# A change to a kernel

A Trainium2 kernel in raw Bass. Each change is traced through the code before it is run; then its result is given, and at the end why.

## The inputs

From the reference program:

~~~python
D_MODEL = 1024
BATCH = 1
SEQ = 256
DEPTH = 1
GRID_W = 64
HEAD_DIM = 64
NA_HEADS = 8
NA_KH_MAX = 8
NA_KW = 16
NA_WIDTH = NA_HEADS * HEAD_DIM
SWA_Q_HEADS = 8
SWA_KV_HEADS = 2
SWA_WINDOW = 128
SWA_BLOCK = 128
SWA_Q_WIDTH = SWA_Q_HEADS * HEAD_DIM
SWA_KV_WIDTH = SWA_KV_HEADS * HEAD_DIM
ROPE_THETA = 500000.0
ROPE_DIM = HEAD_DIM // 4
D_FF = 4 * D_MODEL
IN_WIDTH = 3 * NA_WIDTH + SWA_Q_WIDTH + 2 * SWA_KV_WIDTH + 2 * D_MODEL
IN_SPLITS = [
    NA_WIDTH,
    2 * NA_WIDTH,
    3 * NA_WIDTH,
    3 * NA_WIDTH + SWA_Q_WIDTH,
    3 * NA_WIDTH + SWA_Q_WIDTH + SWA_KV_WIDTH,
    3 * NA_WIDTH + SWA_Q_WIDTH + 2 * SWA_KV_WIDTH,
    3 * NA_WIDTH + SWA_Q_WIDTH + 2 * SWA_KV_WIDTH + D_MODEL,
]
DEEPNORM_ALPHA = (2.0 * DEPTH) ** 0.25
DEEPNORM_BETA = (8.0 * DEPTH) ** -0.25
LN_EPS = 1e-5
MASK_VALUE = -1e30
DEPTH_2 = 2
N_A = DEPTH_2 // 2
N_B = DEPTH_2 - N_A
POOL_WINDOWS = (2, 4, 8, 16)
N_POOL_GROUPS = len(POOL_WINDOWS)
N_KV_HEADS = 4
WINDOW = 128
def setup_inputs(seed=0):
    out = dict(first_inputs(seed))
    for name, value in second_inputs(seed + 1).items():
        if name != "x":
            out[name + "_2"] = value
    return out
def setup_inputs(seed=0):
    import zlib
    import numpy as np
    out = dict(_drawn_inputs(seed))
    spreads = {}
    factors = {'b_in': 6.442,
     'na_rpb': 8.0,
     'swa_sink': 8.0,
     'w_branch_swa': 2.695,
     'b_ff1': 3.956,
     'sinks_2': 3.289,
     'ffn_conv_b_2': 3.724}
    for name, (base, spread) in spreads.items():
        noise = np.random.default_rng([zlib.crc32(name.encode()), seed]).standard_normal(out[name].shape)
        drawn = base * np.exp(spread * noise) if base else spread * noise
        out[name] = __import__('jax').numpy.asarray(drawn.astype(out[name].dtype))
    for name, factor in factors.items():
        out[name] = (out[name] * factor).astype(out[name].dtype)
    return out
~~~

## The kernel

This version passes the check below. Parts that the changes do not touch are left out, as marked.

~~~python
from contextlib import ExitStack
import numpy as np
import concourse.bass as bass
from concourse import mybir
F32 = mybir.dt.float32
F32R = mybir.dt.float32r
BF16 = mybir.dt.bfloat16
I32 = mybir.dt.int32
ALU = mybir.AluOpType
ACT = mybir.ActivationFunctionType
AX_X = mybir.AxisListType.X
P = 128
T = 256
TT = T // P
D = 1024
DC = D // P
HD = 64
# ... lines 18 to 33 left out
UNIT = 2048
UC = UNIT // DC
WIDE = UNIT // 2
RING = 3
U_QKV = 0
U_GATE = U_QKV + 9
# ... lines 40 to 79 left out
UP_INDEX = {n: q for q, n in enumerate(output_tile_units())}
# ... lines 81 to 104 left out
HALF = D // 2
# ... lines 106 to 109 left out
X_LN0, X_O1, X_MIXED, X_LN1, X_POOL, X_FFN0, X_KV, X_Q, X_O2, X_FFN1 = range(10)
# ... lines 111 to 146 left out
class Straight:
# ... lines 148 to 151 left out
    def up(self, q):
# ... lines 153 to 155 left out
class Looped:
# ... lines 157 to 162 left out
    def up(self, q):
# ... lines 164 to 166 left out
STRAIGHT = Straight()
GLU_ROUNDS = (PAIRS2 - 5) // 2
def build(nc, x, w_stream, params, consts, bands, rpb, positions, out):
    ctx = ExitStack()
    with ctx:
# ... lines 172 to 179 left out
        x_hi = [x_both[s][:, :, 0, :] for s in range(2)]
        x_lo = [x_both[s][:, :, 1, :] for s in range(2)]
# ... lines 182 to 186 left out
        ident = sb("ident", [P, P])
# ... lines 188 to 198 left out
        proj = sb("proj", [P, 18, T])
# ... lines 200 to 212 left out
        v_tok_swa = sb("v_tok_swa", [P, TT, P])
# ... lines 214 to 218 left out
        gates = sb("gates", [P, 2 * DC, T])
        scores = [sb(f"scores{s}", [P, 2 * T]) for s in range(2)]
        probs = [sb(f"probs{s}", [P, 2 * T]) for s in range(3)]
        probs_t = [sb(f"probs_t{s}", [P, 2 * T]) for s in range(2)]
# ... lines 223 to 231 left out
        gflat = gates[:, :, :].rearrange("p c n -> p (c n)")
        rows4 = gflat.rearrange("p (a n) -> p a n", a=4)
        row_0, row_a, row_b = rows4[:, 0:2, :], rows4[:, 0:4:3, :], rows4[:, 1:3, :]
        band = proj[:, DC + 2:16, :].rearrange("p c n -> p (c n)")[:, 0:len(POOL_WINDOWS) * BAND_W]
        x_tok = gates[:, 0:8, :].rearrange("p (t c) n -> p t (c n)", t=TT)
        xn_tok = gates[:, 8:16, :].rearrange("p (t c) n -> p t (c n)", t=TT)
        pos_i = probs[0][:, 0:T].bitcast(I32)
        tmp_rot = [gates[:, 12:14, :], gates[:, 14:16, :]]
        angle = [scores[0][:, 0:T], scores[0][:, T:2 * T], scores[1][:, 0:T], scores[1][:, T:2 * T]]
        v_tok2 = v_tok[:, :, 0:4 * HD]
        rotated = [proj[:, a:a + 2, :] for a in (2, 12, 14, 16, 12)]
        ups = ctx.enter_context(nc.psum_tensor("ups", [P, RING + 1, 2 * T], F32))
        up = [ups[:, b, :] for b in (0, 2, 3)]
# ... lines 245 to 250 stand in the diff
        turned_bank = [down[0], down[1], ups[:, 0, :], ups[:, 1, :], ups[:, 0, :]]
        wo_bank = [[ups[:, 2, :], ups[:, 1, :]], [ups[:, 3, :], ups[:, 0, :]]]
        far_hi = {U_WO + 2: x_both[X_Q % 2][:, 0:DC // 2, :, :].rearrange("p c s n -> p (c s n)")}
        far_lo = {U_WO + 2: x_both[X_Q % 2][:, DC // 2:DC, :, :].rearrange("p c s n -> p (c s n)")}
        slot_free = {U_WO + 2: U_WO, U_GLU1 + 1: U_WO}
        def hi_of(n):
# ... lines 257 to 262 stand in the diff
        def pool_chunks(buf, t, half):
            return buf[X_POOL % 2][:, 4 * half:4 * half + 4, t * P:(t + 1) * P]
        def diff_chunks(t, half):
            return diff[:, 4 * half:4 * half + 4, t * P:(t + 1) * P]
        def pool_count(t, half):
            return 2 * (2 * t + half) + 2
        value_bank = [up[U_VALUE % RING], up[(U_VALUE + 1) % RING]]
        wout_bank = [[down[0], down[1]], [up[2], up[0]]]
# ... lines 271 to 275 left out
        na_bank = [down[0], down[1], up[2], up[0]]
# ... lines 277 to 284 left out
        w_lo_ready = sem("w_lo_ready")
        unit_done = sem("unit_done")
        up_read = sem("up_read")
        x_hi_ready = sem("x_hi_ready")
        x_ready = sem("x_ready")
# ... lines 290 to 343 left out
        v_ready = sem("v_ready")
        s_done = sem("s_done")
        s_ready = sem("s_ready")
# ... lines 347 to 351 left out
        pt_ready = sem("pt_ready")
        o_done = sem("o_done")
# ... lines 354 to 378 left out
        def ccol(name, c=0, n=1):
            return con[:, CON[name] + c:CON[name] + c + n]
# ... lines 381 to 386 left out
        hi_count, at_ = {}, 0
# ... lines 388 to 409 left out
        def _(sp):
# ... lines 411 to 420 left out
            def load_unit(n):
                sp.wait_ge(w_lo_ready, n - RING + 1)
# ... lines 423 to 441 left out
            for swapped, first_after in STREAM_BREAKS:
                rounds = (swapped - first) // RING
                with sp.Fori(0, rounds) as i:
                    for k in range(RING):
                        s = (first + k) % RING
                        sp.wait_ge(w_lo_ready, first - RING + k + 1 + RING * i)
# ... lines 448 to 460 left out
        def _(pool):
# ... lines 462 to 465 left out
            g.memset(ident[:, :], 0.0).then_inc(ident_zero, 1)
# ... lines 467 to 522 left out
            def glu_products(rounds, base):
                def product(at, j, j0):
                    pool.wait_ge(gelu_ready, at.pair(j + 1))
                    pool.wait_ge(conv_ready, at.pair(j + 1))
                    if j > j0:
                        pool.wait_ge(mid_ready, PAIRS1 + at.pair(j))
                    g.tensor_tensor(glu_m, glu_g, glu_c[1], ALU.mult).then_inc(mid_f32, 1)
# ... lines 530 to 547 left out
        def _(act):
            chain = Chain(act, act_chain)
            a = nc.scalar
            def split(at, n):
# ... lines 552 to 557 left out
                a.activation(hi_of(n), w32[s][:, :], ACT.Copy).then_inc(w_hi_ready, 1)
            def next_split(at, n):
                if n + RING < N_UNITS:
                    split(at, n + RING)
            split(STRAIGHT, 0)
            act.wait_ge(par_landed, 16)
            for c in range(DC):
                if c % 2 == 0:
                    act.wait_ge(ln0_turned, c // 2 + 1)
                a.activation(x_hi[X_LN0 % 2][:, c, :], turned_chunk(c), ACT.Identity, bias=pcol("ln0_b", c),
                             scale=pcol("ln0_g", c)).then_inc(x_hi_ready, 1)
# ... lines 569 to 579 left out
            for n in range(U_QKV, U_GATE):
# ... lines 581 to 591 left out
                if n == U_VALUE + 1:
                    for t in range(TT):
                        a.activation(v_tok[:, t, :], value_bank[t][:, :], ACT.Copy).then_inc(up_read, 1)
                elif n != U_VALUE:
                    for t in range(2):
                        ins = a.activation(proj[:, 2 * n + t, :], up[n % RING][:, t * T:(t + 1) * T], ACT.Identity,
                                           bias=pcol("b_in", 2 * n + t))
                    ins.then_inc(up_read, 1)
                next_split(STRAIGHT, n)
            def exps(h, spans, sink):
                act.wait_ge(negmax_ready, h + 1)
                if h >= 3:
                    act.wait_ge(pt_done, h - 2)
                for t, (lo, hi) in enumerate(spans):
                    ins = a.activation(probs[h % 3][:, lo:hi], scores[h % 2][:, lo:hi], ACT.Exp,
                                       bias=small[:, 0, 2 * h + t:2 * h + t + 1],
                                       accum_out=small[:, 1, 2 * h + t:2 * h + t + 1])
                if sink is not None:
                    ins = a.activation(small[:, 2, 2 * h:2 * h + 2], small[:, 0, 2 * h:2 * h + 2], ACT.Exp, bias=sink)
# ... lines 611 to 651 stand in the diff
                if gr == 2:
                    next_split(STRAIGHT, U_BRANCH + 2)
                act.wait_ge(mixed_ready, gr + 1)
                a.activation(x_hi[X_MIXED % 2][:, 2 * gr:2 * gr + 2, :], raw[:, 2 * gr:2 * gr + 2, :], ACT.Copy,
                             scale=0.5).then_inc(x_hi_ready, 1)
            next_split(STRAIGHT, U_BRANCH + 3)
            act.wait_ge(mixed_ready, 4)
            load_rows(row_a, 1, row_a_landed)
# ... lines 660 to 662 left out
            for c in range(DC):
                if c % 2 == 0:
                    act.wait_ge(x_turned, 4 * TURN_LN1 + c // 2 + 1)
                a.activation(x_hi[X_LN1 % 2][:, c, :], turned_chunk(c), ACT.Identity, bias=pcol("ln1_b", c),
                             scale=pcol("ln1_g", c)).then_inc(x_hi_ready, 1)
            next_split(STRAIGHT, U_WOUT + 3)
            def relu_square(at, n, j):
# ... lines 670 to 676 left out
                ins.then_inc(up_read, 1)
                act.wait_ge(up_read, at.up(UP_INDEX[n] + 1))
                a.activation(mid_hi[j % 3], relu_v, ACT.Square).then_inc(mid_hi_ready, 1)
            def joint_relu_square(at, n, j):
# ... lines 681 to 687 left out
                a.activation(mid_hi[j % 3], relu_v, ACT.Copy).then_inc(mid_hi_ready, 1)
# ... lines 689 to 700 left out
            act.wait_ge(x_ready, DC * X_LN1 + DC)
# ... lines 702 to 722 left out
            def pool_upper(t, half):
                act.wait_ge(diff_done, 2 * t + half + 1)
                a.activation(pool_chunks(x_hi, t, half), diff_chunks(t, half), ACT.Copy).then_inc(x_hi_ready, 2)
            for t in range(TT):
# ... lines 727 to 729 left out
                if t == 0:
# ... lines 731 to 733 left out
                    a.activation(part, part, ACT.Copy, scale=stat[:, MIXPRE0, 2:3]).then_inc(band_scaled, 1)
# ... lines 735 to 748 left out
            def fill(k_post, k_pre, name, which):
# ... lines 750 to 753 left out
                for c in range(DC):
                    if c % 2 == 0:
                        act.wait_ge(x_turned, 4 * TURN[k_post] + c // 2 + 1)
                    a.activation(x_hi[which % 2][:, c, :], turned_chunk(c), ACT.Copy, scale=pcol(name, c))\
                        .then_inc(x_hi_ready, 1)
# ... lines 759 to 771 left out
            def glu_pair(at, base, layer, j):
# ... lines 773 to 778 left out
                for kind in range(2):
                    if joint(j):
                        act.wait_ge(unit_done, at.unit(units[kind] + 1))
                        a.activation(pair_view(probs[kind][:, :]), glu_halves(kind)[1], ACT.Copy).then_inc(low_copied, 1)
# ... lines 783 to 786 left out
                    act.wait_ge(up_read, at.up(UP_INDEX[units[kind]] + 1))
                    if layer or j:
                        act.wait_ge(mid_f32, at.pair(first + j))
                    for t in range(2):
                        col = 16 * at.pair(j) + 8 * kind + 4 * t
# ... lines 792 to 803 left out
                a.activation(mid_hi[2 if ends else j % 2][:, :, :], glu_m, ACT.Copy).then_inc(mid_hi_ready, 1)
# ... lines 805 to 828 left out
            for c in range(DC):
                if c % 4 == 0:
                    act.wait_ge(x_turned, 4 * TURN[FFNPOST0] + c // 2 + 2)
                a.activation(x_hi[X_KV % 2][:, c, P:T], turned_token(c, 1), ACT.Copy, scale=pcol("kv_g", c))\
                    .then_inc(x_hi_ready, 1)
# ... lines 834 to 837 left out
            for c in range(DC):
                if c % 4 == 0:
                    act.wait_ge(x_ready, DC * X_KV + c + 4)
                a.activation(pair_view(x_hi[X_Q % 2][:, c, :]), turned_tokens(c), ACT.Copy, scale=pcol("mix_pre1", c))\
                    .then_inc(x_hi_ready, 1)
# ... lines 843 to 903 left out
        def _(pe):
            m = nc.tensor.matmul
            def product(out_ap, w_cols, slot, xh, xl, first, last):
                m(out_ap, w_hi[slot][:, w_cols:w_cols + P], xl, start=first, stop=False, skip_group_check=True)
                m(out_ap, w_hi[slot][:, w_cols:w_cols + P], xh, start=False, stop=False, skip_group_check=True)
                return m(out_ap, w_lo[slot][:, w_cols:w_cols + P], xh, start=False, stop=last, skip_group_check=True)
# ... lines 910 to 917 left out
            def tile(at, n, t, fill, chunks_from=None):
                s = n % RING
                if t == 0:
                    pe.wait_ge(w_lo_ready, at.unit(n + 1))
                    if reads_before(n):
                        pe.wait_ge(up_read, at.up(reads_before(n)))
                for c in range(DC):
                    if chunks_from is not None and t == 0:
                        pe.wait_ge(x_ready, chunks_from + c + 1)
                    ins = product(up[s][:, t * T:(t + 1) * T], c * UC + t * P, s, x_hi[fill % 2][:, c, :],
                                  x_lo[fill % 2][:, c, :], c == 0, c == DC - 1)
                if t == 1:
                    ins.then_inc(unit_done, 1)
            def first_unit(n, fill, low="with", ahead_of_low=None, second_halves=None):
                s = n % RING
                pe.wait_ge(*((w_lo_ready, n + 1) if low == "with" else (w_hi_ready, n + 1)))
                if reads_before(n):
                    pe.wait_ge(up_read, reads_before(n))
# ... lines 936 to 940 left out
                for c in range(DC):
                    if c % 2 == 0 or fill != X_MIXED:
                        pe.wait_ge(x_hi_ready, hi_ready(fill, c))
# ... lines 944 to 948 left out
                if low == "second":
                    pe.wait_ge(w_lo_ready, n + 1)
                    for c in range(DC):
                        term(lo_of(n), x_hi[fill % 2], c, False, False)
                for c in range(DC):
                    pe.wait_ge(x_ready, DC * fill + c + 1)
# ... lines 955 to 957 left out
                if low == "last":
                    pe.wait_ge(w_lo_ready, n + 1)
# ... lines 960 to 962 left out
            def joint_tile(bank, s, t, fill):
                for c in range(0, DC, 2):
                    cols = [slice(k * UC + t * P, k * UC + (t + 1) * P) for k in (c, c + 1)]
                    for k, w in zip((c, c + 1), cols):
                        m(bank, w_hi[s][:, w], x_both[fill % 2][:, k, :, :], start=(k == 0), stop=False,
                          skip_group_check=True)
# ... lines 969 to 972 left out
            def glu_tile(at, n, t, fill, kind, joint):
                s = n % RING
                if t == 0:
                    pe.wait_ge(w_lo_ready, at.unit(n + 1))
                    if reads_before(n):
                        pe.wait_ge(up_read, at.up(reads_before(n)))
                bank = glu_bank(kind, t)
# ... lines 980 to 987 left out
            def joint_unit(at, n, fill):
                s = n % RING
                pe.wait_ge(w_lo_ready, at.unit(n + 1))
                pe.wait_ge(up_read, at.up(reads_before(n)))
# ... lines 992 to 997 left out
            def first_glu_units(base, fill, k_pre, k_post):
                pe.wait_ge(w_hi_ready, base + 2)
                for n in (base, base + 1):
                    if reads_before(n):
                        pe.wait_ge(up_read, reads_before(n))
# ... lines 1003 to 1007 left out
                for c in range(DC):
                    pe.wait_ge(x_hi_ready, hi_ready(fill, c))
# ... lines 1010 to 1013 left out
                pe.wait_ge(w_lo_ready, base + 1)
                for c in range(DC):
                    term(0, lo_of(base), x_hi[fill % 2], c, False, False)
                for c in range(DC):
                    pe.wait_ge(x_ready, DC * fill + c + 1)
# ... lines 1019 to 1023 left out
                pe.wait_ge(w_lo_ready, base + 2)
# ... lines 1025 to 1030 left out
            def last_sums(n, pairs):
                for t in range(TT):
                    for k, (slot, ready) in enumerate(pairs):
# ... lines 1034 to 1036 left out
                        for qs in (((0, 1),) if t == 0 else ((0,), (1,))):
                            whole = [(q, c, slice(c * D + q * HALF, c * D + (q + 1) * HALF)) for q in qs for c in range(2)]
                            for q, c, w in whole:
                                m(down[2 * t + q][:, :], mid_lo[slot][:, c, ts], w_hi[sl][:, w], start=False, stop=False,
                                  skip_group_check=True)
                                m(down[2 * t + q][:, :], mid_hi[slot][:, c, ts], w_hi[sl][:, w], start=False, stop=False,
                                  skip_group_check=True)
                            pe.wait_ge(w_lo_ready, n + k + 1)
# ... lines 1045 to 1051 left out
            def last_sums_by_bank(n, pairs):
                for t in range(TT):
                    for q in range(2):
                        for k, (slot, ready) in enumerate(pairs):
                            sl, ts = (n + k) % RING, slice(t * P, (t + 1) * P)
                            pe.wait_ge(mid_ready, ready)
                            pe.wait_ge(w_lo_ready, n + k + 1)
# ... lines 1059 to 1066 left out
            def sum_unit(at, n, j, slots, first):
                s = n % RING
                pe.wait_ge(w_lo_ready, at.unit(n + 1))
# ... lines 1070 to 1111 left out
            for t in range(TT):
                for c in range(DC):
                    if t and c in (0, 2):
                        pe.wait_ge(xn_part, c // 2 + 1)
                    elif c == 4 * t:
                        pe.wait_ge(xn_ready, t + 1)
                    ins = nc.tensor.transpose(down[c // 2][:, (c % 2) * T + t * P:(c % 2) * T + (t + 1) * P],
                                              xn_tok[:, t, c * P:(c + 1) * P], ident[:, :])
                    if t and c % 2:
# ... lines 1121 to 1127 stand in the diff
                if n == U_VALUE:
                    pe.wait_ge(up_read, reads_before(U_VALUE + 1))
                    pe.wait_ge(x_ready, DC)
                for t in range(TT):
                    for c in range(4):
                        x = 4 * (n - U_VALUE) + c
                        ins = wide_product(value_bank[t][:, :], x_hi[X_LN0 % 2][:, x, t * P:(t + 1) * P],
                                           x_lo[X_LN0 % 2][:, x, t * P:(t + 1) * P], w_hi[s][:, :], w_lo[s][:, :], x)
                ins.then_inc(unit_done, 1)
            def partners1(first, bank):
                pe.wait_ge(up_read, first // 2 + 1)
                pe.wait_ge(con_landed, 16)
                for tl in range(2):
                    ins = m(bank[:, tl * T:(tl + 1) * T], ccol("perm1", 0, P), proj[:, first + tl, :], start=(tl == 0),
# ... lines 1142 to 1149 left out
            def low_weights(n, c, stop):
                pe.wait_ge(w_lo_ready, n + 1)
                return chunk_term(n, lo_of(n), x_hi, c, False, stop)
            def low_operand(n, c, stop):
                pe.wait_ge(x_ready, DC * X_LN0 + c + 1)
# ... lines 1155 to 1157 left out
            for c in range(DC):
                pe.wait_ge(x_hi_ready, hi_ready(X_LN0, c))
# ... lines 1160 to 1178 left out
            nc.tensor.transpose(aux[:, 0:P], vec_cols[:, :], ident[:, :]).then_inc(vec_turned, 1)
            for n in range(U_QKV + 2, U_GATE):
                if n in (U_VALUE, U_VALUE + 1):
                    value_unit(n)
                    continue
                tile(STRAIGHT, n, 0, X_LN0)
                if n == U_QKV + 7:
                    partners1(12, down[0])
                if n == U_QKV + 8:
# ... lines 1188 to 1199 stand in the diff
            def turn(h, plan):
                pe.wait_ge(pn_ready, h + 1)
                if h >= 1:
                    pe.wait_ge(pt_ready, h)
                for src, dst in plan:
                    ins = nc.tensor.transpose(down[2][:, dst:dst + P], probs[h % 3][:, src:src + P], ident[:, :])
# ... lines 1206 to 1219 stand in the diff
            full = [(0, 0, T), (T, 1, T)]
            full_turn = [(t * T + kc * P, kc * T + t * P) for kc in range(TT) for t in range(TT)]
            full_attend = [(kc, kc * T, T, 0) for kc in range(TT)]
            def score1(h):
                if h == 0:
                    pe.wait_ge(rot_read, 2)
                if h == 8:
                    pe.wait_ge(rot_ready, 3)
                if h < 8:
                    score_pair(h, h // 2, 4 + h // 2, full)
                else:
                    score_pair(h, 12 + (h - 8) // 2, 16, full)
            def attend1(h):
                if h == 0:
                    pe.wait_ge(up_read, UP_INDEX[U_VALUE + 1] + 1)
                    pe.wait_ge(v_ready, 1)
                    pe.wait_ge(rot_read, 3)
                def v(half, kc):
                    if h < 8:
                        return v_tok[:, kc, (h + half) * HD:(h + half + 1) * HD]
                    return v_tok_swa[:, kc, half * HD:(half + 1) * HD]
                attend_pair(h, h // 2, X_O1, v, full_attend)
            def branch_tile(q, o):
                n = U_BRANCH + q
                swa, half = q // 2, q % 2
                if o == 0:
                    pe.wait_ge(w_lo_ready, n + 1)
                    pe.wait_ge(x_ready, DC * X_O1 + 4 * swa + 4)
                bank = (na_bank, swa_bank)[swa][2 * half + o // 2]
                for c in range(4):
                    ins = product(bank[:, (o % 2) * T:(o % 2 + 1) * T], c * 512 + o * P, n % RING,
                                  x_hi[X_O1 % 2][:, 4 * swa + c, :], x_lo[X_O1 % 2][:, 4 * swa + c, :],
# ... lines 1252 to 1285 stand in the diff
                    branch_tile(q, o)
            xm_hi, xm_lo = x_hi[X_MIXED % 2], x_lo[X_MIXED % 2]
            def wout_tile(n, t):
                s, (part, q) = n % RING, divmod(n - U_WOUT, 2)
                pe.wait_ge(w_lo_ready, n + 1)
                for c in range(4 * part, 4 * part + 4):
                    pe.wait_ge(x_ready, DC * X_MIXED + c + 1)
# ... lines 1293 to 1347 left out
            pe.wait_ge(up_read, UP_INDEX[U_GLU0])
            def pooled(t):
                pe.wait_ge(band_scaled, t + 1)
                if t:
                    pe.wait_ge(x_ready, DC * X_POOL + pool_count(0, 1))
# ... lines 1353 to 1363 left out
            def pool_part(gr, t, lower):
                out_ap = down[2 * t + gr // 2][:, (gr % 2) * UC:(gr % 2 + 1) * UC]
                if lower:
                    pe.wait_ge(x_ready, DC * X_POOL + pool_count(t, gr // 2))
                else:
                    pe.wait_ge(x_hi_ready, hi_count[X_POOL] + pool_count(t, gr // 2))
                for c in range(2):
                    x, w = 2 * gr + c, slice(gr * 512 + c * UC, gr * 512 + (c + 1) * UC)
                    high, low = x_hi[X_POOL % 2][:, x, t * P:(t + 1) * P], x_lo[X_POOL % 2][:, x, t * P:(t + 1) * P]
                    if lower:
                        ins = m(out_ap, low, w_hi[n % RING][:, w], start=False, stop=(c == 1), skip_group_check=True)
                    else:
                        m(out_ap, high, w_hi[n % RING][:, w], start=(c == 0 and gr % 2 == 0), stop=False,
                          skip_group_check=True)
# ... lines 1378 to 1380 left out
            pe.wait_ge(w_lo_ready, n + 1)
# ... lines 1382 to 1439 left out
            pe.wait_ge(w_lo_ready, U_KV + 1)
            pe.wait_ge(up_read, UP_INDEX[U_GLU1])
# ... lines 1442 to 1446 left out
            for c in range(DC):
                pe.wait_ge(x_hi_ready, hi_ready(X_KV, c))
                kv_upper(1, c)
            for part in range(2):
                for t in range(TT):
                    for c in range(4 * part, 4 * part + 4):
                        pe.wait_ge(*((x_ready, DC * X_KV + c + 1) if t else (kv_lo_ready, c + 1)))
# ... lines 1454 to 1456 left out
            pe.wait_ge(w_lo_ready, U_KV + 2)
# ... lines 1458 to 1497 left out
            for c in range(DC):
                pe.wait_ge(x_ready, DC * X_Q + c + 1)
                for t in range(TT):
                    query_term(U_Q, t, c, x_lo, hi_of)
            pe.wait_ge(w_lo_ready, U_Q + 1)
# ... lines 1503 to 1512 left out
            def score2(h):
# ... lines 1514 to 1519 left out
                for k, (col, t, keys) in enumerate(causal):
                    for half in range(2):
                        rows_ = slice(half * HD, (half + 1) * HD)
# ... lines 1523 to 1531 left out
            def out_chunk(q, c, t):
                n = U_WO + c // 4 * 2 + q
                pe.wait_ge(w_lo_ready, n + 1)
                pe.wait_ge(*((qk_ready, 5) if q else (qk_read, 5)))
                pe.wait_ge(x_ready, DC * X_O2 + c + 1)
# ... lines 1537 to 1547 left out
            def wide_queries(t, first, last):
                n = U_Q + 2 + first // 4
                pe.wait_ge(w_lo_ready, n + 1)
# ... lines 1551 to 1593 left out
        def _(dve):
            v = nc.vector
            chain = Chain(dve, dve_chain)
            def split(at, n):
                s = n % RING
                dve.wait_ge(w_hi_ready, at.unit(n + 1))
                v.tensor_tensor(lo_of(n), w32[s][:, :], hi_of(n).bitcast(F32), ALU.subtract).then_inc(w_lo_ready, 1)
            def next_split(at, n):
                if n + RING < N_UNITS:
                    split(at, n + RING)
# ... lines 1604 to 1620 left out
            def lower_affine(name, which):
                before = {X_LN0: 0, X_LN1: DC}[which]
                for c in range(0, DC, 2):
                    dve.wait_ge(x_hi_ready, hi_ready(which, c + 1))
                    for k in (c, c + 1):
                        v.scalar_tensor_tensor(out=h_feat[:, k, :], in0=turned_chunk(k), scalar=pcol(name + "_g", k),
                                               in1=x_hi[which % 2][:, k, :].bitcast(F32), op0=ALU.mult,
                                               op1=ALU.subtract).then_inc(h_ready, 1)
                    for k in (c, c + 1):
                        dve.wait_ge(h_ready, before + k + 1)
                        v.tensor_scalar(x_lo[which % 2][:, k, :], h_feat[:, k, :], pcol(name + "_b", k), None, ALU.add)\
                            .then_inc(x_ready, 1)
# ... lines 1633 to 1653 left out
                v.tensor_scalar(neg_sink1[:, :], pcol("sink1", 0, HEADS_SWA), -1.0, None, ALU.mult)
                v.tensor_scalar(neg_sink2[:, :], pcol("sink2", 0, HEADS_2), -1.0, None, ALU.mult).then_inc(small_ready, 1)
            def rotate(r, bank, tiles, count, cos, sin):
                dve.wait_ge(rot_done, r)
                src = bank[:, 0:count * T].rearrange("p (t n) -> p t n", t=count)
                t_ = tmp_rot[r % 2][:, 0:count, :]
                v.tensor_tensor(t_, src, sin.unsqueeze(1).to_broadcast([P, count, T]), ALU.mult).then_inc(rot_read, 1)
                chain.link(v.tensor_tensor(proj[:, tiles:tiles + count, :], proj[:, tiles:tiles + count, :],
                                           cos.unsqueeze(1).to_broadcast([P, count, T]), ALU.mult))
                dve.wait_ge(rot_read, r)
                v.tensor_tensor(proj[:, tiles:tiles + count, :], proj[:, tiles:tiles + count, :], t_, ALU.add)\
                    .then_inc(rot_ready, 1)
# ... lines 1666 to 1671 left out
            for n in range(U_QKV, U_GATE - 1):
# ... lines 1673 to 1677 left out
                if n == U_QKV + 1:
                    dve.wait_ge(vec_turned, 1)
                    v.tensor_copy(vec_rows[:, :], aux[:, 0:P]).then_inc(vec_copied, 1)
                if n == U_QKV + 2:
                    dve.wait_ge(const_ready, 1)
                    v.tensor_copy(ident_bf[:, :], ident[:, :])
                    v.tensor_copy(mask2_bf[:, :], ccol("mask2", 0, P + T)).then_inc(mask_ready, 1)
                    dve.wait_ge(trig_ready, 2)
                    v.tensor_scalar(sin2[:, :], sin2[:, :], ccol("sign2"), None, ALU.mult).then_inc(sin_signed, 1)
                if n in (U_QKV + 4, U_QKV + 5):
                    first_base(n - U_QKV - 4)
                if n == U_QKV + 6:
                    rotate(1, down[0], 12, 2, ccol("cos1", 0, T), ccol("sin1", 0, T))
            def scores_out(h, bias, spans, neg_sink, width):
# ... lines 1692 to 1698 stand in the diff
                    .then_inc(s_ready, 1)
                dve.wait_ge(s_ready, h + 1)
                if width == 2 * T:
                    ins = v.tensor_reduce(small[:, 0, 2 * h:2 * h + 2], dst, AX_X, ALU.max, negate=True)
                else:
                    for t, (lo, hi) in enumerate(spans):
                        ins = v.tensor_reduce(small[:, 0, 2 * h + t:2 * h + t + 1], scores[h % 2][:, lo:hi], AX_X,
                                              ALU.max, negate=True)
# ... lines 1707 to 1709 left out
                                          ALU.min)
                ins.then_inc(negmax_ready, 1)
            def denominators(h, with_sink):
                dve.wait_ge(p_ready, h + 1)
                src = small[:, 1, 2 * h:2 * h + 2]
                if with_sink:
                    chain.link(v.tensor_tensor(small[:, 3, 2 * h:2 * h + 2], src, small[:, 2, 2 * h:2 * h + 2], ALU.add))
# ... lines 1717 to 1731 stand in the diff
                if h == 0:
                    dve.wait_ge(bias_ready, 1)
                    dve.wait_ge(small_ready, 1)
                if h < 8:
                    scores_out(h, shifted(region, REGION, h * BIAS_W), spans1, None, 2 * T)
                else:
                    scores_out(h, shifted(con, N_CON, CON["swa_mask"]), spans1, neg_sink1[:, h - 8:h - 7], 2 * T)
            scores1(0)
# ... lines 1740 to 1762 stand in the diff
                dve.wait_ge(unit_done, U_BRANCH + half + 1)
                for gr in range(2 * half, 2 * half + 2):
                    ins = v.scalar_tensor_tensor(out=na_part[gr], in0=gates[:, 2 * gr:2 * gr + 2, :], scalar=1.0,
                                                 in1=pair_view(na_bank[gr][:, :]), op0=ALU.add, op1=ALU.mult)
                chain.link(ins)
            def mixed(half):
                dve.wait_ge(unit_done, U_BRANCH + 2 + half + 1)
                for gr in range(2 * half, 2 * half + 2):
                    chain.link(v.scalar_tensor_tensor(out=raw[:, 2 * gr:2 * gr + 2, :],
                                                      in0=gates[:, DC + 2 * gr:DC + 2 * gr + 2, :], scalar=1.0,
# ... lines 1773 to 1775 left out
                for gr in range(2 * half, 2 * half + 2):
                    dve.wait_ge(x_hi_ready, hi_count[X_MIXED] + gr + 1)
                    v.scalar_tensor_tensor(out=x_lo[X_MIXED % 2][:, 2 * gr:2 * gr + 2, :],
                                           in0=raw[:, 2 * gr:2 * gr + 2, :], scalar=0.5,
                                           in1=x_hi[X_MIXED % 2][:, 2 * gr:2 * gr + 2, :].bitcast(F32),
                                           op0=ALU.mult, op1=ALU.subtract).then_inc(x_ready, 2)
# ... lines 1782 to 1789 left out
            def rows_out(k):
                dve.wait_ge(rows_done, ROWS.index(k) + 1)
                v.tensor_copy(rows[:, 0:T], down[0][:, 0:T]).then_inc(rows_ready, 1)
# ... lines 1793 to 1802 left out
            def lower(fills):
                for name, which in fills:
                    for c in range(DC):
                        dve.wait_ge(x_hi_ready, hi_count[which] + (c | 1) + 1)
                        v.scalar_tensor_tensor(out=x_lo[which % 2][:, c, :], in0=turned_chunk(c), scalar=pcol(name, c),
                                               in1=x_hi[which % 2][:, c, :].bitcast(F32), op0=ALU.mult,
                                               op1=ALU.subtract).then_inc(x_ready, 1)
# ... lines 1810 to 1850 left out
            def joint_relu_square(at, n, j):
                s = j % 3
                dve.wait_ge(low_copied, at.pair(j - 1))
                v.tensor_tensor(ff_sum, glu_halves(0)[0], pair_view(probs[0][:, :]), ALU.add).then_inc(up_read, 1)
                dve.wait_ge(up_read, at.up(UP_INDEX[n] + 1))
# ... lines 1856 to 1904 left out
            for t in range(TT):
# ... lines 1906 to 1914 left out
                for q in range(2):
                    v.scalar_tensor_tensor(out=tok(s_tok, t, q), in0=tok(s_tok, t, q), scalar=moments[:, t, 0:1],
                                           in1=row_half(row_b, 0, q), op0=ALU.subtract, op1=ALU.mult).then_inc(centred, 1)
# ... lines 1918 to 1922 left out
            def pool_lower(t, half):
                dve.wait_ge(x_hi_ready, hi_count[X_POOL] + pool_count(t, half))
                v.tensor_tensor(pool_chunks(x_lo, t, half), diff_chunks(t, half), pool_chunks(x_hi, t, half).bitcast(F32),
                                ALU.subtract).then_inc(x_ready, 2)
# ... lines 1927 to 1935 left out
            def add_half(k, t, q, pieces=1):
                dve.wait_ge(post_gained, 4 * POST.index(k) + 2 * t + q + 1)
                dve.wait_ge(rstd_ready, ROOT[k, t] + 1)
                width = HALF // pieces
# ... lines 1940 to 1947 left out
            def gain_half(k, banks, row, t, q):
# ... lines 1949 to 1951 left out
                v.tensor_tensor(tok(s_tok, t, q), banks[t][q][:, :], row_half(*row, q), ALU.mult).then_inc(post_gained, 1)
# ... lines 1953 to 1987 left out
            def glu_pair(at, base, layer, j, k_pre):
# ... lines 1989 to 1991 left out
                for kind in range(2):
# ... lines 1993 to 2007 left out
                    for tap in (1, 0):
                        for t in range(2):
                            col = 16 * at.pair(j) + 8 * kind + 4 * t
# ... lines 2011 to 2070 left out
            def rotate_tokens(i, src, t0, tiles, heads):
# ... lines 2072 to 2076 left out
                dst = rotated[i].rearrange("p a n -> p (a n)").rearrange("p (t n) -> p t n", **shape)
# ... lines 2078 to 2168 left out
    for half in range(2):
# ... lines 2170 to 2211 left out
    half = HD // 8
# ... lines 2213 to 2259 left out
~~~

## The check

Each version is built for the chip and then run in the instruction-level simulator with its race detector on. The run must end, and the outputs must be finite and agree with the reference within bounds. A version can fail by a data race, a semaphore race, a deadlock, NaN or inf, wrong values, a read of memory that it has not written, or a refusal by the build. The simulator fills memory that was never written with NaN and refuses most reads of bytes that still belong to an earlier tile.

## Change 1, to the kernel above

~~~diff
--- before.py
+++ after.py
@@ -245,6 +245,10 @@
         aux = ups[:, 1, :]
         downs = ctx.enter_context(nc.psum_tensor("downs", [P, 4, 2 * T], F32))
         down = [downs[:, b, :] for b in (0, 2, 1, 3)]
+        score_bank = [down[0], down[1], up[2], aux]
+        gate_bank = [up[0], up[1]]
+        probs_t1 = [probs_t[0][:, :], probs_t[1][:, :], *[proj[:, a:a + 2, :].rearrange("p a n -> p (a n)") for a in (8, 10)]]
+        ROUNDS_A = 4
         kv_bank = [ups[:, 2, :], ups[:, 3, :]]
         query_bank = [ups[:, 0, :], ups[:, 1, :]]
         wide_bank = [ups[:, 2, :], ups[:, 3, :]]
@@ -257,6 +261,8 @@
             return far_hi[n] if n in far_hi else w_hi[n % RING][:, :]
         def lo_of(n):
             return far_lo[n] if n in far_lo else w_lo[n % RING][:, :]
+        def attended(chunk):
+            return down[3][:, chunk % 2 * T:(chunk % 2 + 1) * T]
         def wide(w, c):
             return w.rearrange("p (h c n) -> p h c n", h=2, c=4)[:, :, c % 4, :]
         diff = ups[:, :, :].rearrange("p b (c n) -> p (b c) n", c=2)
@@ -611,41 +617,57 @@
                 ins.then_inc(p_ready, 1)
             def probs_out(h, width):
                 act.wait_ge(pt_done, h + 1)
-                if h >= 2:
+                if h >= 16:
                     act.wait_ge(o_done, h - 1)
-                a.activation(probs_t[h % 2][:, 0:width], down[2][:, 0:width], ACT.Copy).then_inc(pt_ready, 1)
+                elif h >= 4:
+                    act.wait_ge(o_done, h - 3)
+                dst = probs_t1[h % 4] if h < 16 else probs_t[h % 2]
+                a.activation(dst[:, 0:width], down[2][:, 0:width], ACT.Copy).then_inc(pt_ready, 1)
             def attention_out(h, fill, chunk):
-                act.wait_ge(o_done, h + 1)
-                bank = down[3] if fill == X_O2 else (down[3], aux)[chunk % 2]
+                act.wait_ge(o_done, h + 1 if fill == X_O2 else 4 * (chunk // 2) + 4)
+                src = down[3][:, 0:T] if fill == X_O2 else attended(chunk)
                 if fill == X_O1 and chunk < HEADS_NA // 2:
-                    ins = a.activation(x_hi[fill % 2][:, chunk, :], bank[:, 0:T], ACT.Identity,
+                    ins = a.activation(x_hi[fill % 2][:, chunk, :], src, ACT.Identity,
                                        bias=pcol("b_in", 2 * U_VALUE + chunk))
                 else:
-                    ins = a.activation(x_hi[fill % 2][:, chunk, :], bank[:, 0:T], ACT.Copy)
+                    ins = a.activation(x_hi[fill % 2][:, chunk, :], src, ACT.Copy)
                 ins.then_inc(x_hi_ready, 1)
             def sink1(h):
                 return None if h < 8 else pcol("sink1", h - 8)
             spans1 = [(0, T), (T, 2 * T)]
-            exps(0, spans1, None)
-            exps(1, spans1, None)
-            for p in range(8):
-                probs_out(2 * p, 2 * T)
-                for h in (2 * p + 2, 2 * p + 3):
-                    if h < 16:
-                        exps(h, spans1, sink1(h))
-                probs_out(2 * p + 1, 2 * T)
-                n = U_GATE + p
-                act.wait_ge(unit_done, n + 1)
-                if p == 0:
+            def gate(k):
+                act.wait_ge(unit_done, U_GATE + k + 1)
+                if k == 0:
                     act.wait_ge(small_ready, 1)
                     act.wait_ge(base_ready, 1)
                 for t in range(2):
-                    c = 2 * p + t
-                    ins = a.activation(gates[:, c, :], up[n % RING][:, t * T:(t + 1) * T], ACT.Tanh,
+                    c = 2 * k + t
+                    ins = a.activation(gates[:, c, :], gate_bank[k % 2][:, t * T:(t + 1) * T], ACT.Tanh,
                                        bias=half_gate_bias[:, c:c + 1], scale=0.5)
                 ins.then_inc(up_read, 1)
-                next_split(STRAIGHT, n)
-                attention_out(2 * p + 1, X_O1, p)
+                next_split(STRAIGHT, U_GATE + k)
+            for h in range(3):
+                exps(h, spans1, None)
+            for r in range(ROUNDS_A):
+                h = 4 * r
+                gate(2 * r)
+                if r:
+                    attention_out(h - 3, X_O1, 2 * r - 2)
+                    attention_out(h - 1, X_O1, 2 * r - 1)
+                probs_out(h, 2 * T)
+                exps(h + 3, spans1, sink1(h + 3))
+                probs_out(h + 1, 2 * T)
+                if r + 1 < ROUNDS_A:
+                    exps(h + 4, spans1, sink1(h + 4))
+                probs_out(h + 2, 2 * T)
+                if r + 1 < ROUNDS_A:
+                    exps(h + 5, spans1, sink1(h + 5))
+                gate(2 * r + 1)
+                probs_out(h + 3, 2 * T)
+                if r + 1 < ROUNDS_A:
+                    exps(h + 6, spans1, sink1(h + 6))
+            attention_out(13, X_O1, 6)
+            attention_out(15, X_O1, 7)
             next_split(STRAIGHT, U_BRANCH)
             next_split(STRAIGHT, U_BRANCH + 1)
             for gr in range(4):
@@ -1121,7 +1143,15 @@
                         ins.then_inc(ln0_turned, 1)
             keep_busy_early(3)
             def gate_tile(k):
-                tile(STRAIGHT, U_GATE + k // 2, k % 2, X_LN0)
+                n, t = U_GATE + k // 2, k % 2
+                if t == 0:
+                    pe.wait_ge(w_lo_ready, n + 1)
+                    pe.wait_ge(up_read, UP_INDEX[n - 2 if n - 2 >= U_GATE else n - RING] + 1)
+                for c in range(DC):
+                    ins = product(gate_bank[k // 2 % 2][:, t * T:(t + 1) * T], c * UC + t * P, n % RING,
+                                  x_hi[X_LN0 % 2][:, c, :], x_lo[X_LN0 % 2][:, c, :], c == 0, c == DC - 1)
+                if t == 1:
+                    ins.then_inc(unit_done, 1)
             def value_unit(n):
                 s = n % RING
                 pe.wait_ge(w_lo_ready, n + 1)
@@ -1188,12 +1218,12 @@
                     partners1(14, down[1])
                 tile(STRAIGHT, n, 1, X_LN0)
             def score_pair(h, q_tile, k_tile, plan):
-                if h >= 2:
-                    pe.wait_ge(s_ready, h)
+                if h >= 4:
+                    pe.wait_ge(s_ready, h - 2)
                 for k, (col, t, keys) in enumerate(plan):
                     for half in range(2):
                         rows_ = slice(half * HD, (half + 1) * HD)
-                        ins = m(down[half][:, col:col + keys], proj[rows_, q_tile, t * P:(t + 1) * P],
+                        ins = m(score_bank[h % 4 + half][:, col:col + keys], proj[rows_, q_tile, t * P:(t + 1) * P],
                                 proj[rows_, k_tile, 0:keys], start=(k == 0), stop=True, skip_group_check=True)
                         if k == len(plan) - 1:
                             ins.then_inc(s_done, 1)
@@ -1206,14 +1236,15 @@
                 ins.then_inc(pt_done, 1)
             def attend_pair(h, chunk, fill, v, plan):
                 pe.wait_ge(pt_ready, h + 2)
-                banks = (down[3],) if fill == X_O2 else (down[3], aux)
-                if chunk >= len(banks):
-                    pe.wait_ge(x_ready, DC * fill + chunk - len(banks) + 1)
-                bank = banks[chunk % len(banks)]
+                read = chunk if fill == X_O2 else chunk // 2 * 2
+                if read:
+                    pe.wait_ge(x_ready, DC * fill + read)
+                bank = down[3][:, 0:T] if fill == X_O2 else attended(chunk)
+                turned = probs_t if fill == X_O2 else probs_t1[h % 4:h % 4 + 2]
                 for k, (kc, src, width, q0) in enumerate(plan):
                     for half in range(2):
                         ins = m(bank[half * HD:(half + 1) * HD, q0:q0 + width], v(half, kc),
-                                probs_t[half][:, src:src + width], start=(k == 0), stop=(k == len(plan) - 1),
+                                turned[half][:, src:src + width], start=(k == 0), stop=(k == len(plan) - 1),
                                 skip_group_check=True)
                         if k == len(plan) - 1:
                             ins.then_inc(o_done, 1)
@@ -1252,34 +1283,36 @@
                                   c == 0 and o % 2 == 0, c == 3)
                 if o == 3:
                     ins.then_inc(unit_done, 1)
-            PAIRS_A = 8
             score1(0)
             gate_tile(0)
             pe.wait_ge(up_read, 9)
             pe.wait_ge(vec_copied, 1)
-            m(aux[:, 0:T], ccol("perm1", 0, P), proj[:, 16, :], start=True, stop=True, skip_group_check=True)\
+            m(down[3][:, 0:T], ccol("perm1", 0, P), proj[:, 16, :], start=True, stop=True, skip_group_check=True)\
                 .then_inc(rot_done, 1)
             for kc in range(TT):
-                ins = nc.tensor.transpose(aux[:, T + kc * P:T + (kc + 1) * P], proj[:, 17, kc * P:(kc + 1) * P], ident[:, :])
+                ins = nc.tensor.transpose(down[3][:, T + kc * P:T + (kc + 1) * P], proj[:, 17, kc * P:(kc + 1) * P],
+                                          ident[:, :])
             ins.then_inc(v_turned, 1)
+            score1(2)
             gate_tile(1)
-            for p in range(PAIRS_A):
-                if p + 1 < PAIRS_A:
-                    score1(2 * p + 2)
-                turn(2 * p, full_turn)
-                if p + 1 < PAIRS_A:
-                    gate_tile(2 * p + 2)
+            for r in range(ROUNDS_A):
+                if r:
+                    attend1(4 * r - 4)
+                    attend1(4 * r - 2)
+                if r + 1 < ROUNDS_A:
+                    score1(4 * r + 4)
+                    score1(4 * r + 6)
                 else:
                     pe.wait_ge(s_ready, 16)
-                    branch_tile(0, 0)
-                    branch_tile(0, 1)
-                turn(2 * p + 1, full_turn)
-                if p + 1 < PAIRS_A:
-                    gate_tile(2 * p + 3)
-                else:
-                    branch_tile(0, 2)
-                    branch_tile(0, 3)
-                attend1(2 * p)
+                for k in range(4):
+                    turn(4 * r + k, full_turn)
+                    if 4 * r + k + 2 < 16:
+                        gate_tile(4 * r + k + 2)
+                    else:
+                        branch_tile(0, 2 * (k - 2))
+                        branch_tile(0, 2 * (k - 2) + 1)
+            attend1(12)
+            attend1(14)
             pe.wait_ge(up_read, U_BRANCH)
             for q in range(1, 4):
                 for o in range(4):
@@ -1692,7 +1725,7 @@
                 dve.wait_ge(s_done, h + 1)
                 if h >= 2:
                     dve.wait_ge(p_ready, h - 1)
-                dst, src = scores[h % 2][:, 0:width], down[h % 2][:, 0:width]
+                dst, src = scores[h % 2][:, 0:width], score_bank[h % 4][:, 0:width]
                 if width == 2 * T:
                     dst, src = pair_view(dst), pair_view(src)
                 v.scalar_tensor_tensor(out=dst, in0=src, scalar=SCALE, in1=bias, op0=ALU.mult, op1=ALU.add)\
@@ -1717,15 +1750,15 @@
                     src = small[:, 3, 2 * h:2 * h + 2]
                 v.reciprocal(small[:, 4, 2 * h:2 * h + 2], src).then_inc(rden_ready, 1)
             def attention_out(fill, chunk):
-                dve.wait_ge(x_hi_ready, hi_count[fill] + chunk + 1)
-                bank = down[3] if fill == X_O2 else (down[3], aux)[chunk % 2]
+                dve.wait_ge(x_hi_ready, hi_count[fill] + (chunk if fill == X_O2 else chunk | 1) + 1)
+                src = down[3][:, 0:T] if fill == X_O2 else attended(chunk)
                 high = x_hi[fill % 2][:, chunk, :].bitcast(F32)
                 if fill == X_O1 and chunk < HEADS_NA // 2:
-                    ins = v.scalar_tensor_tensor(out=x_lo[fill % 2][:, chunk, :], in0=bank[:, 0:T],
+                    ins = v.scalar_tensor_tensor(out=x_lo[fill % 2][:, chunk, :], in0=src,
                                                  scalar=pcol("b_in", 2 * U_VALUE + chunk), in1=high, op0=ALU.add,
                                                  op1=ALU.subtract)
                 else:
-                    ins = v.tensor_tensor(x_lo[fill % 2][:, chunk, :], bank[:, 0:T], high, ALU.subtract)
+                    ins = v.tensor_tensor(x_lo[fill % 2][:, chunk, :], src, high, ALU.subtract)
                 ins.then_inc(x_ready, 1)
             spans1 = [(0, T), (T, 2 * T)]
             def scores1(h):
@@ -1740,23 +1773,31 @@
             scores1(1)
             denominators(0, False)
             dve.wait_ge(v_turned, 1)
-            v.tensor_copy(v_tok_swa[:, :, :], aux[:, T:2 * T].rearrange("p (k c) -> p k c", k=TT)).then_inc(v_ready, 1)
-            rotate(3, aux, 16, 1, ccol("cos1", 0, T), ccol("sin1", 0, T))
+            v.tensor_copy(v_tok_swa[:, :, :], down[3][:, T:2 * T].rearrange("p (k c) -> p k c", k=TT)).then_inc(v_ready, 1)
+            rotate(3, down[3], 16, 1, ccol("cos1", 0, T), ccol("sin1", 0, T))
             denominators(1, False)
+            scores1(2)
             next_split(STRAIGHT, U_GATE - 1)
-            for p in range(8):
-                if p + 1 < 8:
-                    scores1(2 * p + 2)
-                    scores1(2 * p + 3)
-                if p:
-                    next_split(STRAIGHT, U_GATE + p - 1)
-                if p + 1 < 8:
-                    denominators(2 * p + 2, p >= 3)
-                if p:
-                    attention_out(X_O1, p - 1)
-                if p + 1 < 8:
-                    denominators(2 * p + 3, p >= 3)
-            next_split(STRAIGHT, U_GATE + 7)
+            scores1(3)
+            for r in range(ROUNDS_A):
+                h, more = 4 * r, r + 1 < ROUNDS_A
+                denominators(h + 2, h + 2 >= 8)
+                if more:
+                    scores1(h + 4)
+                next_split(STRAIGHT, U_GATE + 2 * r)
+                if more:
+                    scores1(h + 5)
+                denominators(h + 3, h + 3 >= 8)
+                if r:
+                    attention_out(X_O1, 2 * r - 2)
+                    attention_out(X_O1, 2 * r - 1)
+                if more:
+                    denominators(h + 4, h + 4 >= 8)
+                    scores1(h + 6)
+                    denominators(h + 5, h + 5 >= 8)
+                    scores1(h + 7)
+                next_split(STRAIGHT, U_GATE + 2 * r + 1)
+            attention_out(X_O1, 6)
             attention_out(X_O1, 7)
             na_part = [pair_view(buf[:, :]) for buf in (scores[0], scores[1], probs[0], probs[1])]
             def na_gated(half):
~~~

### Trace

1. Hunks in order.
- Names: `score_bank` = down[0], down[1], up[2], aux. `gate_bank` = up[0], up[1]. `probs_t1` = two `probs_t` buffers plus proj tiles 8-9 and 10-11. `ROUNDS_A` = 4. `attended(chunk)` gives halves of down[3].
- ACT: `probs_out`, `attention_out`, a new `gate`, and four rounds of four heads; semaphores pt_done, o_done, unit_done, x_hi_ready.
- PE: `gate_tile` gets its own banks and up_read wait; `score_pair` uses four banks; `attend_pair` uses down[3] halves and four turned buffers; the key rotation and value transposes move from aux to down[3]; the schedule becomes rounds.
- DVE: `scores_out` reads `score_bank[h % 4]`; `attention_out` waits for a pair of chunks; v_tok_swa copy and `rotate(3, ...)` read down[3]; the schedule becomes rounds.

2. Score banks. Could PE overwrite unread scores? `score_pair(h)` writes banks h%4 and h%4+1; their previous heads are h-4 and h-3. `pe.wait_ge(s_ready, h - 2)` at h=4 asks 2 (heads 0, 1); at h=6 asks 4; at h=14 asks 12 (heads 10, 11). `scores_out` reads `score_bank[h % 4]`, the same bank. First uses: down[0] and down[1] follow rot_read 2. `score1(2)` writes up[2] and aux after `pe.wait_ge(up_read, 9)` (unit 8 was in up[2]) and `pe.wait_ge(vec_copied, 1)` (DVE's read of aux). Closed.

3. Gate banks. Unit 9 goes to up[0], whose last unit was 6; the wait is `UP_INDEX[6] + 1`. Unit 10 goes to up[1], last unit 7, with the same form. Unit 11 goes to up[0] and waits for unit 9; unit 16 goes to up[1] and waits for unit 14. ACT reads `gate_bank[k % 2]` and PE writes `gate_bank[k // 2 % 2]` with k the tile number, so unit k agrees. up[2] belongs only to the scores here. Both tiles of a unit are awaited by `unit_done, U_GATE + k + 1`, so ACT never reads a gate bank PE is still filling.

4. down[3] for rotation. PE writes `down[3][:, 0:T]`, then transposes into T:2T. Would DVE read the bank while PE transposes? `dve.wait_ge(v_turned, 1)` precedes both DVE reads and is raised by the last transpose. `attend1(0)` rewrites the bank only after v_ready 1 and rot_read 3. Closed.

5. down[3] for attention. Each `attend_pair` adds 2 to o_done. Chunks 0 and 1 share a bank. The Trainium skill's PSUM page says `first_mm` clears bits over the bank and quadrants, leaving data. Chunk 1's start comes after chunk 0's group is complete, so chunk 0's values survive; the two halves are in different quadrants. ACT waits `4 * (chunk // 2) + 4`: 4, 8, 12, 16, hence both chunks are written and PE is out of the bank. DVE waits `chunk | 1`, so ACT has read both. PE's next pair waits `DC * fill + read`, read = 2, 4, 6, so DVE has read both. No two engines meet in the bank, which that page would call a collision.

6. Turned buffers. `probs_out(4)` waits o_done 1. Is 1 enough when the pair gives 2? On the last k, half 0 increments first and reads `turned[0]`, head 0's buffer; matmuls complete in program order. Head 5 asks 2. Head 15 asks 12, given by pair 10. `probs_t1[h % 4:h % 4 + 2]` at h=2 gives the proj buffers, written by heads 2 and 3 before `pt_ready` 4. Shapes are [P, 512] fp32. Value units do not fill proj tiles 8-11: the ACT loop skips units U_VALUE and U_VALUE+1, and the printed score tiles are 0-7 and 12-16.

7. Is proj 10-11 touched by others? `band` lies within proj 10 to 15, and its load is in left-out lines. Tiles 12-15 are read until `score1(14)`, whereas tiles 10-11 are now read until `attend1(14)`. A load gated on the last score alone would race; the deciding line is left out, so no fault can be asserted.

8. Deadlock, round 0. PE: score1(0), tile 0, rotation, score1(2), tile 1, score1(4) needs s_ready 2, score1(6) needs s_ready 4. DVE reaches scores1(3) after denominators(1) (exps 1), scores1(2) and a split of unit 11 whose upper part ACT made in the QKV loop. So 4 arrives before any turn. ACT's exps(2) needs scores1(2), then gate(0) needs unit_done 10 from tile 1, already queued before the turns. Turn(0) gives probs_out(0); exps(3) has negmax 4. exps(4) needs scores1(4), which needs p_ready 3. Tile 4 (unit 11) needs gate(0)'s read and w_lo_ready 12. exps(5) needs scores1(5), after DVE's split of unit 12, whose upper half is issued in gate(0). gate(1) needs tiles 2 and 3, after turns 0 and 1. exps(6) needs scores1(6) and pt_done 4. All advance.

9. Round 1. attend1(0) and attend1(2) need pt_ready 2 and 4, present. score1(10) needs s_ready 8: scores1(7) needs p_ready 6, from exps(5) of round 0. gate(2) has tiles 4, 5. ACT then reads chunks 0, 1 and continues. DVE denominators(6) needs exps(6), done; scores1(9) needs exps(7), issued after probs_out(4). DVE's attention_out follows denominators(7) and supplies x_ready for attend1(4) in round 2. No cycle.

10. Last round. s_ready 16 comes from scores1(15) in round 2, which needs p_ready 14, exps(13), also round 2. Heads covered: ACT 0-2, 3-6, 7-10, 11-14, 15; DVE denominators 0, 1, then 2-5, 6-9, 10-13, 14, 15. Gate tiles end at 15 with r=3, k=1. `branch_tile(0, 0)` needs w_lo_ready 18, made by DVE's next_split(14) in round 2, and x_ready for chunks 0-3, also round 2. Branch 0 writes down[0] and down[1], freed by s_ready 16. The wait `up_read, U_BRANCH` frees up[0] before branch 1; later branches wait for eight chunks.

11. Reuse of probs by `na_part`: DVE waits unit_done of branch 0, which PE raises after turn(15), so probs[0] has been read. The score buffers have been consumed by exps(15), a predecessor of that turn.

12. Second layer. `probs_out`, `attend_pair` and `attention_out` keep old banks and counts for X_O2 or h >= 16. `scores_out` has no such branch: any call with h = 18 would read up[2] while the unedited `score2` could only have used older names. Does layer two call it? Its DVE calls and `score2`'s output lines are left out. The `mask2_bf` operand suggests masks are put in on PE, which would make a separate read natural, but this is not shown.

13. Weighing. Every printed wait in the rewritten attention closes. The riskiest new access is down[3] shared by two chunks, closed by `chunk | 1` and `pe.wait_ge(x_ready, DC * fill + read)`. Unseen places remain: a layer-two use of `scores_out` (wrong values) and the band load over proj 10-11 (data race). The printed lines forecast a pass.

Verdict before the run: it passes the check (chance of passing: 71 in 100).

### Result

The version passed the check. It also gave the right result on a Trainium2 chip.

## Why change 1 passed

A near version failed with a data race:

~~~text
PsumBankConflict: PSUM bank conflict (core 0): Activation READ(downs) and the earlier PE WRITE(downs) both use PSUM bank 7, partitions 0-31, and nothing orders them: the earlier instruction is PE instruction #611 and engine Activation is only synchronized with PE instructions through #608.
Prior Instruction I-2672 :  PE Matmult out=[dt.float32@downs_set+1792:[[2048, 64], [1, 256]]] in=[dt.float32@proj_set+2304:[[4608, 128], [1, 256]], dt.float32@v_tok_set+640:[[1024, 128], [1, 64]]] start_tensor_calc=False stop_tensor_calc=True tile_size=(128, 64) tile_position=(0, 0)  update:S[o_done]++1
[cut]
~~~

From that version to this one:

~~~diff
--- before.py
+++ after.py
@@ -625,5 +625,5 @@
                 a.activation(dst[:, 0:width], down[2][:, 0:width], ACT.Copy).then_inc(pt_ready, 1)
             def attention_out(h, fill, chunk):
-                act.wait_ge(o_done, h + 1)
+                act.wait_ge(o_done, h + 1 if fill == X_O2 else 4 * (chunk // 2) + 4)
                 src = down[3][:, 0:T] if fill == X_O2 else attended(chunk)
                 if fill == X_O1 and chunk < HEADS_NA // 2:
@@ -1237,7 +1237,7 @@
             def attend_pair(h, chunk, fill, v, plan):
                 pe.wait_ge(pt_ready, h + 2)
-                behind = 1 if fill == X_O2 else 2
-                if chunk >= behind:
-                    pe.wait_ge(x_ready, DC * fill + chunk - behind + 1)
+                read = chunk if fill == X_O2 else chunk // 2 * 2
+                if read:
+                    pe.wait_ge(x_ready, DC * fill + read)
                 bank = down[3][:, 0:T] if fill == X_O2 else attended(chunk)
                 turned = probs_t if fill == X_O2 else probs_t1[h % 4:h % 4 + 2]
@@ -1751,5 +1751,5 @@
                 v.reciprocal(small[:, 4, 2 * h:2 * h + 2], src).then_inc(rden_ready, 1)
             def attention_out(fill, chunk):
-                dve.wait_ge(x_hi_ready, hi_count[fill] + chunk + 1)
+                dve.wait_ge(x_hi_ready, hi_count[fill] + (chunk if fill == X_O2 else chunk | 1) + 1)
                 src = down[3][:, 0:T] if fill == X_O2 else attended(chunk)
                 high = x_hi[fill % 2][:, chunk, :].bitcast(F32)
~~~

The most fragile place is `down[3]`, where `attended(chunk)` puts an even and an odd chunk in the two halves of one bank. The PSUM page of the Trainium skill states the rule: two engines on one bank and quadrant collide even at disjoint columns.

The near version let ACT start after `act.wait_ge(o_done, h + 1)`. For chunk 0, called with h = 1, that is 2, met when pair 0 ends. The message's PE write is at `downs_set+1792` = 3 × 512 + 256, the second half of `down[3]`. Its value operand at +640 = 512 + 128 is key block 1, head 2, so this is chunk 1. The ACT read is likely chunk 0's; the cut message does not print it.

Now ACT waits for `4 * (chunk // 2) + 4`, which is 4 for chunks 0 and 1, so PE has finished both. `chunk | 1` holds DVE until ACT has read both. `pe.wait_ge(x_ready, DC * fill + read)` holds PE until DVE has read the pair. The message shows only the first of these orders being missed. By the code, the old `behind = 2` let PE write chunk 2 after chunk 0's read alone, and the old DVE count let DVE read while ACT read the odd chunk; neither was reported in a run.

The kernel before the change kept odd chunks apart in `aux`.

The trace in hindsight. The forecast was right. Step 5 decided it, closing all three orders on `down[3]`: ACT at 4, 8, 12, 16, DVE at `chunk | 1`, PE at `read` = 2, 4, 6. Step 7 rested on left-out lines for the `band` load over proj tiles 10-11, and step 12 on left-out layer-two lines, with a guess from `mask2_bf`. The simulator pass, with its race detector on, settles both doubts for the check; the chip run shows right results there, not the absence of a race on every timing. Neither named fault showed up in the passing version.

To carry over. When a change packs two results that several engines handle into the halves of one PSUM bank, check that every wait of the writer and of each reader counts the whole pair, since disjoint columns in the same quadrants still collide.
